# Seven-product scheme extended to the last chunk pair's second output half in the FFN, with its weight sums held in storage shared with T

A Trainium2 kernel in raw Bass, reviewed for correctness before it was run.

## The reference

~~~python
import jax
import jax.numpy as jnp
from jax import lax
import numpy as np
D_MODEL = 2048
BATCH = 1
SEQ = 256
DEPTH = 2
RET_HEAD_DIM = 256
RET_HEADS = (D_MODEL // 2) // RET_HEAD_DIM
RET_WIDTH = RET_HEADS * RET_HEAD_DIM
RET_CHUNK = 128
POOL_WINDOWS = (2, 4, 8, 16)
POOL_WIDTH = D_MODEL - RET_WIDTH
POOL_GROUP = POOL_WIDTH // len(POOL_WINDOWS)
EVEN_IN = 4 * RET_WIDTH + POOL_WIDTH
ATTN_HEAD_DIM = 64
ATTN_Q_HEADS = D_MODEL // ATTN_HEAD_DIM
ATTN_KV_HEADS = ATTN_Q_HEADS // 8
ATTN_GROUP = ATTN_Q_HEADS // ATTN_KV_HEADS
ATTN_Q_WIDTH = ATTN_Q_HEADS * ATTN_HEAD_DIM
ATTN_KV_WIDTH = ATTN_KV_HEADS * ATTN_HEAD_DIM
ODD_IN = ATTN_Q_WIDTH + 2 * ATTN_KV_WIDTH
WINDOW = 128
ATTN_BLOCK = 128
D_FF = 5632
CONV_WIDTH = 3
N_EVEN = (DEPTH + 1) // 2
N_ODD = DEPTH // 2
DEEPNORM_ALPHA = (2 * DEPTH) ** 0.25
DEEPNORM_BETA = (8 * DEPTH) ** -0.25
LN_EPS = 1e-5
kernel_name = 'hybrid_retention_pool_swa_sink_convffn'
def layer_norm(x, g, b):
    xf = x.astype(jnp.float32)
    mu = jnp.mean(xf, axis=-1, keepdims=True)
    var = jnp.mean(jnp.square(xf - mu), axis=-1, keepdims=True)
    return ((xf - mu) * lax.rsqrt(var + LN_EPS) * g + b).astype(x.dtype)
def head_norm(y):
    mu = jnp.mean(y, axis=-1, keepdims=True)
    var = jnp.mean(jnp.square(y - mu), axis=-1, keepdims=True)
    return (y - mu) * lax.rsqrt(var + LN_EPS)
def retention_chunkwise(q, k, v):
    B, S, H, dk = q.shape
    C = RET_CHUNK
    N = S // C
    log_gamma = jnp.log1p(-(2.0 ** (-5.0 - jnp.arange(H, dtype=jnp.float32))))
    qc = q.reshape(B, N, C, H, dk)
    kc = (k * dk ** -0.5).reshape(B, N, C, H, dk)
    vc = v.reshape(B, N, C, H, v.shape[-1])
    pos = jnp.arange(C, dtype=jnp.float32)
    diff = pos[:, None] - pos[None, :]
    decay_in = jnp.where(diff[None] >= 0,
                         jnp.exp(log_gamma[:, None, None] * jnp.maximum(diff, 0.0)[None]), 0.0)
    scores = jnp.einsum('bnihd,bnjhd->bnhij', qc, kc) * decay_in
    inner = jnp.einsum('bnhij,bnjhe->bnihe', scores, vc)
    zeta = jnp.exp(log_gamma[:, None] * (C - 1.0 - pos)[None, :])
    kv = jnp.einsum('bnjhd,hj,bnjhe->bnhde', kc, zeta, vc)
    chunk_decay = jnp.exp(log_gamma * C)[:, None, None]
    def step(state, kv_n):
        return state * chunk_decay + kv_n, state
    init = jnp.zeros((B, H, dk, vc.shape[-1]), jnp.float32)
    _, prev = lax.scan(step, init, jnp.moveaxis(kv, 1, 0))
    prev = jnp.moveaxis(prev, 0, 1)
    xi = jnp.exp(log_gamma[:, None] * (pos + 1.0)[None, :])
    cross = jnp.einsum('bnihd,bnhde,hi->bnihe', qc, prev, xi)
    return (inner + cross).reshape(B, S, H, vc.shape[-1])
def multiscale_pool(u, pool_w, pool_scale):
    B, S, _ = u.shape
    uf = u.astype(jnp.float32)
    cs = jnp.cumsum(uf, axis=1)
    t = jnp.arange(S)
    outs = []
    for gi, w in enumerate(POOL_WINDOWS):
        lo, hi = gi * POOL_GROUP, (gi + 1) * POOL_GROUP
        csg = cs[..., lo:hi]
        lagged = jnp.pad(csg, ((0, 0), (w, 0), (0, 0)))[:, :S]
        count = jnp.minimum(t + 1, w).astype(jnp.float32)[None, :, None]
        pooled = (csg - lagged) / count - uf[..., lo:hi]
        outs.append(pooled @ pool_w[gi].astype(jnp.float32))
    return (jnp.concatenate(outs, axis=-1) * pool_scale.astype(jnp.float32)).astype(u.dtype)
def retention_pool_mixer(x, w_in, pool_w, pool_scale, w_out):
    B, S, _ = x.shape
    h = x @ w_in
    q, k, v, g, u = jnp.split(h, [RET_WIDTH, 2 * RET_WIDTH, 3 * RET_WIDTH, 4 * RET_WIDTH], axis=-1)
    heads = lambda a: a.astype(jnp.float32).reshape(B, S, RET_HEADS, RET_HEAD_DIM)
    y = head_norm(retention_chunkwise(heads(q), heads(k), heads(v))).reshape(B, S, RET_WIDTH)
    y_ret = (jax.nn.silu(g.astype(jnp.float32)) * y).astype(x.dtype)
    y_pool = multiscale_pool(u, pool_w, pool_scale)
    return jnp.concatenate([y_ret, y_pool], axis=-1) @ w_out
def alibi_slopes(n):
    start = 2.0 ** (-8.0 / n)
    return start ** jnp.arange(1, n + 1, dtype=jnp.float32)
def with_prev_block(a):
    pad = [(0, 0), (1, 0)] + [(0, 0)] * (a.ndim - 2)
    prev = jnp.pad(a[:, :-1], pad)
    return jnp.concatenate([prev, a], axis=2)
def swa_sink_attention(x, w_qkv, b_qkv, sinks, w_out):
    B, S, _ = x.shape
    L = ATTN_BLOCK
    NB = S // L
    h = x @ w_qkv + b_qkv
    q, k, v = jnp.split(h, [ATTN_Q_WIDTH, ATTN_Q_WIDTH + ATTN_KV_WIDTH], axis=-1)
    q = q.reshape(B, NB, L, ATTN_KV_HEADS, ATTN_GROUP, ATTN_HEAD_DIM)
    kb = with_prev_block(k.reshape(B, NB, L, ATTN_KV_HEADS, ATTN_HEAD_DIM))
    vb = with_prev_block(v.reshape(B, NB, L, ATTN_KV_HEADS, ATTN_HEAD_DIM))
    scores = jnp.einsum('bnikgd,bnjkd->bnkgij', q, kb).astype(jnp.float32) * ATTN_HEAD_DIM ** -0.5
    i = jnp.arange(L)
    j = jnp.arange(2 * L)
    delta = L + i[:, None] - j[None, :]
    s_pos = jnp.arange(NB)[:, None] * L - L + j[None, :]
    valid = (delta >= 0)[None] & (delta < WINDOW)[None] & (s_pos >= 0)[:, None, :]
    slopes = alibi_slopes(ATTN_Q_HEADS).reshape(ATTN_KV_HEADS, ATTN_GROUP)
    bias = -slopes[:, :, None, None] * delta.astype(jnp.float32)
    scores = jnp.where(valid[None, :, None, None], scores + bias[None, None], -jnp.inf)
    sink = sinks.astype(jnp.float32).reshape(ATTN_KV_HEADS, ATTN_GROUP)[None, None, :, :, None, None]
    m = jnp.maximum(jnp.max(scores, axis=-1, keepdims=True), sink)
    p = jnp.exp(scores - m)
    probs = p / (jnp.sum(p, axis=-1, keepdims=True) + jnp.exp(sink - m))
    o = jnp.einsum('bnkgij,bnjkd->bnikgd', probs.astype(vb.dtype), vb)
    return o.reshape(B, S, ATTN_Q_WIDTH) @ w_out
def conv_glu_ffn(x, w_in, conv_w, conv_b, w_out):
    S = x.shape[1]
    h = x @ w_in
    hp = jnp.pad(h, ((0, 0), (CONV_WIDTH - 1, 0), (0, 0)))
    hc = conv_b + hp[:, 0:S] * conv_w[0]
    for kk in range(1, CONV_WIDTH):
        hc = hc + hp[:, kk:kk + S] * conv_w[kk]
    gate, val = jnp.split(hc, 2, axis=-1)
    return (jax.nn.gelu(gate, approximate=False) * val) @ w_out
def setup_inputs(seed: int = 0) -> dict:
    key = jax.random.key(seed)
    ks = jax.random.split(key, 16)
    def nrm(k, shape, scale):
        return jax.random.normal(k, shape, jnp.float32) * scale
    return {
        'x': nrm(ks[0], (BATCH, SEQ, D_MODEL), 1.0),
        'ln_gain': 1.0 + nrm(ks[1], (DEPTH, 2, D_MODEL), 0.02),
        'ln_bias': nrm(ks[2], (DEPTH, 2, D_MODEL), 0.02),
        'even_w_in': nrm(ks[3], (N_EVEN, D_MODEL, EVEN_IN), D_MODEL ** -0.5),
        'pool_w': nrm(ks[4], (N_EVEN, len(POOL_WINDOWS), POOL_GROUP, POOL_GROUP), POOL_GROUP ** -0.5),
        'pool_scale': 1.0 + nrm(ks[5], (N_EVEN, POOL_WIDTH), 0.1),
        'even_w_out': nrm(ks[6], (N_EVEN, D_MODEL, D_MODEL), DEEPNORM_BETA * D_MODEL ** -0.5),
        'attn_w_qkv': nrm(ks[7], (N_ODD, D_MODEL, ODD_IN), D_MODEL ** -0.5),
        'attn_b_qkv': nrm(ks[8], (N_ODD, ODD_IN), 0.02),
        'attn_sinks': nrm(ks[9], (N_ODD, ATTN_Q_HEADS), 0.5),
        'attn_w_out': nrm(ks[10], (N_ODD, ATTN_Q_WIDTH, D_MODEL), DEEPNORM_BETA * ATTN_Q_WIDTH ** -0.5),
        'ffn_w_in': nrm(ks[11], (DEPTH, D_MODEL, 2 * D_FF), D_MODEL ** -0.5),
        'ffn_conv_w': nrm(ks[12], (DEPTH, CONV_WIDTH, 2 * D_FF), CONV_WIDTH ** -0.5),
        'ffn_conv_b': nrm(ks[13], (DEPTH, 2 * D_FF), 0.02),
        'ffn_w_out': nrm(ks[14], (DEPTH, D_FF, D_MODEL), DEEPNORM_BETA * D_FF ** -0.5),
    }
def reference(x, ln_gain, ln_bias, even_w_in, pool_w, pool_scale, even_w_out,
              attn_w_qkv, attn_b_qkv, attn_sinks, attn_w_out,
              ffn_w_in, ffn_conv_w, ffn_conv_b, ffn_w_out):
    for layer in range(DEPTH):
        li = layer // 2
        if layer % 2 == 0:
            mix = retention_pool_mixer(x, even_w_in[li], pool_w[li], pool_scale[li], even_w_out[li])
        else:
            mix = swa_sink_attention(x, attn_w_qkv[li], attn_b_qkv[li], attn_sinks[li], attn_w_out[li])
        x = layer_norm(DEEPNORM_ALPHA * x + mix, ln_gain[layer, 0], ln_bias[layer, 0])
        ffn = conv_glu_ffn(x, ffn_w_in[layer], ffn_conv_w[layer], ffn_conv_b[layer], ffn_w_out[layer])
        x = layer_norm(DEEPNORM_ALPHA * x + ffn, ln_gain[layer, 1], ln_bias[layer, 1])
    return x
_drawn_inputs = setup_inputs
def setup_inputs(seed=0):
    import zlib
    import numpy as np
    out = dict(_drawn_inputs(seed))
    spreads = {}
    factors = {'attn_b_qkv': 8.0, 'attn_sinks': 5.103, 'ffn_conv_b': 6.075}
    for name, (base, spread) in spreads.items():
        noise = np.random.default_rng([zlib.crc32(name.encode()), seed]).standard_normal(out[name].shape)
        drawn = base * np.exp(spread * noise) if base else spread * noise
        out[name] = jnp.asarray(drawn.astype(out[name].dtype))
    for name, factor in factors.items():
        out[name] = (out[name] * factor).astype(out[name].dtype)
    return out
~~~

## The kernel before

This version passed the check below.

Parts that the change does not touch are left out, as marked.

~~~python
from contextlib import ExitStack
import numpy as np
import concourse.bass as bass
from concourse import mybir
F32 = mybir.dt.float32
F32R = mybir.dt.float32r
ALU = mybir.AluOpType
ACT = mybir.ActivationFunctionType
AX_X = mybir.AxisListType.X
P = 128
SEQ, D = 256, 2048
TOK = SEQ // P
KT = D // P
COLS = 512
GK = 4
KG = KT // GK
NCH = D // COLS
D_FF = 5632
FC = D_FF // COLS
FT = 2 * D_FF // P
TPC = COLS // P
CONV = 3
ALPHA = 4 ** 0.25
EPS = 1e-5
RH, RD = 4, 256
RW = RH * RD
WINDOWS = (2, 4, 8, 16)
AH, AD, KVH = 32, 64, 4
PAIRS = AH // 2
MASKED = -1e37
CONSTS = 16 * 14
HALO = max(WINDOWS)
U_CHUNKS = (6, 7)
U_BANKS = {6: (0, 1, 2, 3), 7: (6, 7, 2, 3)}
U_HALVES = {6: (1, 0), 7: (0, 1)}
ARENA = 14864
FORM_WORDS = 6144
RING = 6
HI_LEAD, LO_LEAD = 4, 3
EVEN_COLS = [0, 512, 1024, 1536, 2048, 2560, 4096, 4608, 3072, 3584]
EVEN_OUT_KG = [2, 3, 0, 1]
ODD_COLS = [2048, 0, 512, 1024, 1536]
ODD_OUT_ORDER = [(0, 0), (1, 0), (0, 1), (1, 1), (0, 2), (1, 2), (2, 0), (2, 1), (0, 3), (1, 3), (2, 2), (2, 3)] + \
                [(3, kg) for kg in range(KG)]
ODD_OUT_BANKS = [0, 2, 4, 0]
ODD_OUT_ENDS = {9: 0, 10: 1, 12: 2}
S_EVEN_IN = 0
S_EVEN_OUT = S_EVEN_IN + len(EVEN_COLS) * KG
S_FFN0 = S_EVEN_OUT + NCH * KG
DUOS = FC // 2
PRODUCTS = 7
G_AT, V_AT, Q_AT, C_AT = [0] * FC, [0] * FC, [0] * DUOS, [0] * DUOS
FFN_GROUPS = 0
def place(table, i, n):
    global FFN_GROUPS
    table[i] = FFN_GROUPS
    FFN_GROUPS += n
for chunk in (0, 1):
    place(G_AT, chunk, KG)
    place(V_AT, chunk, KG)
for duo in range(DUOS):
    place(G_AT, 2 * duo + 2, KG)
    place(V_AT, 2 * duo + 2, KG)
    place(Q_AT, duo, PRODUCTS)
    if 2 * duo + 3 < FC:
        place(G_AT, 2 * duo + 3, KG)
        place(V_AT, 2 * duo + 3, KG)
    place(C_AT, duo, PRODUCTS if duo < DUOS - 1 else KG)
TAIL_AT = FFN_GROUPS
FFN_GROUPS += NCH
S_ODD_IN = S_FFN0 + FFN_GROUPS
S_ODD_OUT = S_ODD_IN + len(ODD_COLS) * KG
S_FFN1 = S_ODD_OUT + NCH * KG
S_END = S_FFN1 + FFN_GROUPS
S_FFN = [S_FFN0, S_FFN1]
SUM_12, W_11, SUM_24, W_22, SUM_124, W_21, SUM_ALL = range(PRODUCTS)
SUM_PLACES = {SUM_12: 1, SUM_124: 0, SUM_ALL: 1}
SUM_COUNTS = {SUM_12: 1, SUM_24: 2, SUM_124: 3, SUM_ALL: 4}
QUADS = [(l, p, n) for l in range(2) for p in range(DUOS) for n in ((0, 1) if p < DUOS - 1 else (0,))]
QUAD_AT = [S_FFN[l] + (Q_AT[p] if n == 0 else C_AT[p]) for l, p, n in QUADS]
SUMS = {s + i: (i, 4 * k + n) for k, s in enumerate(QUAD_AT) for i, n in SUM_COUNTS.items()}
SLOT_OF = [s for s in range(S_END) if s not in SUMS or SUMS[s][0] == SUM_24]
LOAD_OF = {s: i for i, s in enumerate(SLOT_OF)}
FORMS = 8
X_11, X_21, D_3, X_12, X_22, D_1, D_2, D_4 = range(FORMS)
FORM_ENDS = [FORMS * l + (FORMS - 1) * ((DUOS - 1) * l + p) for l in range(2) for p in range(DUOS)] + [2 * (FORMS - 1) * (DUOS - 1) + 2 * FORMS]
FORM_AT = {X_12: 0, X_22: 1, D_1: 2, D_2: 3, D_3: 4, D_4: 5}
READS = 9
FILL_X, FILL_RET, FILL_LN0, FILL_LN1, FILL_ATT, FILL_LN2 = 0, 8, 12, 20, 28, 36
FILL_LN = [FILL_LN0, FILL_LN1, FILL_LN2]
ATT_FILLS = 8
ATT_FILL_AT = {-7: [0], -5: [1], 0: [2, 3], 1: [4], 3: [5], 5: [6], 7: [7]}
FIRST_STEPS = [(0, 6), (0, 0), (0, 7), (0, 1), (0, 5), (0, 2), (0, 3), (1, 4), (1, 0), (1, 5), (1, 1), (1, 2), (1, 3),
               (2, 0), (2, 1), (2, 4), (2, 5), (2, 2), (2, 3), (3, 0), (3, 1), (3, 2), (3, 3), (3, 4), (3, 5)]
ENDS = 3
END_TURNS = {6: 0, 8: 1, 11: 2}
HALVES_BY = [1, 4, 5, 8]
# ... lines 98 to 101 left out
TP_EVEN = 0
TP_FFN0 = TP_EVEN + 12
TP_ODD = TP_FFN0 + 4 * FC
TP_FFN1 = TP_ODD + 1 + KT // 2
TP_FFN = [TP_FFN0, TP_FFN1]
RET_AT = 24
PARAMS_AT = 19
POOL_AT = 32
ATT_AT = S_ODD_IN + 2 * KG
BURSTS = PAIRS + 3
# ... lines 112 to 114 left out
def build_trunk(nc, x, ln_gain, ln_bias, even_w_in, pool_w, pool_scale, even_w_out, attn_w_qkv, attn_b_qkv,
# ... lines 116 to 118 left out
    w_even_in, w_even_out = tiled(even_w_in[0]), tiled(even_w_out[0])
    w_qkv, w_att_out = tiled(attn_w_qkv[0]), tiled(attn_w_out[0])
    w_ffn_in = [tiled(ffn_w_in[l]) for l in range(2)]
    w_ffn_out = [tiled(ffn_w_out[l]) for l in range(2)]
    x_t = x[0].rearrange("(a p) d -> p a d", p=P)
    out_t = out[0].rearrange("(a p) d -> p a d", p=P)
    with ExitStack() as ctx:
        sb = lambda name, shape, dt=F32: ctx.enter_context(nc.sbuf_tensor(name, shape, dt))
        sem = lambda name: ctx.enter_context(nc.semaphore(name))
        T = sb("T", [P, KT, 2 * SEQ], F32R)
        with nc.sbuf_tensor("w_lo", [P, RING, GK, COLS], F32R) as w_lo:
            pass
        raw = sb("raw", [P, RING, GK, COLS])
        w_hi = sb("w_hi", [P, RING, GK, COLS], F32R)
        with nc.sbuf_tensor("pw", [P, 4, 2, 256], F32) as pw:
            pass
        gT = sb("gT", [P, TPC, 2 * SEQ], F32R)
        ident = sb("ident", [P, P])
        taps = sb("taps", [P, 8, FT])
# ... lines 138 to 144 left out
        with nc.sbuf_tensor("forms", [P, FORMS - 2, TPC, 2, P], F32R) as forms:
            with nc.sbuf_tensor("sum_lo", [P, 2, GK, COLS], F32R) as sum_lo:
# ... lines 147 to 185 left out
        S = take(2, 2, 3 * P)
        PT = take(2, 3 * P)
# ... lines 188 to 204 left out
        ps = ctx.enter_context(nc.psum_tensor("ps", [P, 8, COLS], F32))
# ... lines 206 to 285 left out
        pool_step = sem("pool_step")
        dve_step = sem("dve_step")
        block = ctx.enter_context(nc.Block())
        ret_bank, mix_bank = 4, 5
        first_banks = (4, 6)
        att_tiles = lambda j: (gT if j < 2 else T)[:, 2 * j:2 * j + 2]
        q_bank = lambda c: 4 if c == 0 else 0
        last_bank = lambda n: (4 + 2 * n) % 8
        tokens = lambda n: half[:, n % 2].rearrange("p t n -> p (t n)")
        def raw_at(s):
            if s in LOAD_OF:
                return raw[:, LOAD_OF[s] % RING]
            return lnp[:, SUM_PLACES[SUMS[s][0]]].rearrange("p (k n) -> p k n", k=GK)
        def lo_at(s):
            return w_lo[:, LOAD_OF[s] % RING] if s in LOAD_OF else sum_lo[:, SUM_PLACES[SUMS[s][0]]]
        def landed(s):
            return raw_landed[LOAD_OF[s] % RING], 16 * (LOAD_OF[s] // RING + 1)
        def form_at(f):
            if f in FORM_AT:
                return forms[:, FORM_AT[f]]
            flat = gT[:].rearrange("p t n -> p (t n)")[:, 1024 * f:1024 * f + 1024]
            return flat.rearrange("p (t h n) -> p t h n", t=TPC, h=2)
        def form_value(f):
            if f == D_3:
                return diff
            g, a = {X_11: (0, 0), D_2: (0, 0), X_21: (0, 1), D_1: (0, 1), X_12: (1, 0), D_4: (1, 0), X_22: (1, 1)}[f]
            return gated[:, g, :, P * a:P * a + P]
        def forms_of(p):
            return [f for f in range(FORMS) if f != X_21 or p == DUOS - 1]
        def form_count(l, p, f):
            return FORM_ENDS[DUOS * l + p] + forms_of(p).index(f) + 1
        def ffn_counts(l):
            return S_FFN[l], TP_FFN[l], (2 + NCH) * l
        @block.sync
        def _(sp):
            def load(s, source):
                i = LOAD_OF[s]
                if i >= RING:
                    sp.wait_ge(used, SLOT_OF[i - RING] + 1)
                sp.dma_start(raw[:, i % RING], source).then_inc(raw_landed[i % RING], 16)
            def load_params(m):
                l, which = divmod(m, 2)
# ... lines 328 to 336 left out
            def hidden(l, s, c, value):
                for kg in range(KG):
                    load(s + kg, w_ffn_in[l][:, GK * kg:GK * kg + GK, cols(c * COLS + value * D_FF)])
            def out_block(l, s, c, n):
                load(s, w_ffn_out[l][:, GK * c:GK * c + GK, cols(n * COLS)])
            def ffn(l):
                base = S_FFN[l]
                def chunk(c):
                    hidden(l, base + G_AT[c], c, 0)
                    hidden(l, base + V_AT[c], c, 1)
                def quad_blocks(p, n, q):
                    out_block(l, q + W_11, 2 * p, 2 * n)
                    out_block(l, q + SUM_24, 2 * p, 2 * n + 1)
                    out_block(l, q + W_22, 2 * p + 1, 2 * n + 1)
                    out_block(l, q + W_21, 2 * p + 1, 2 * n)
                chunk(0)
                chunk(1)
                for p in range(DUOS):
                    a, b = 2 * p, 2 * p + 1
                    chunk(a + 2)
                    quad_blocks(p, 0, base + Q_AT[p])
                    if b + 2 < FC:
                        chunk(b + 2)
                        quad_blocks(p, 1, base + C_AT[p])
                    else:
                        for i in range(KG):
                            out_block(l, base + C_AT[p] + i, (a, b)[i % 2], 2 + i // 2)
                for n in range(NCH):
                    if n == 2:
                        sp.wait_ge(used, base + Q_AT[DUOS - 1] + PRODUCTS)
                        load_params(2 * l + 1)
                    out_block(l, base + TAIL_AT + n, FC - 1, n)
            for n in range(NCH):
                if n == 0:
                    sp.dma_start(xres[:, :, cols(0, 256)], x_t[:, :, cols(0, 256)]).then_inc(x_first, 16)
                    for k in range(GK):
# ... lines 373 to 429 left out
            for n, done, count in ((2, last_second, 1), (0, last_quarter, 1), (3, last_second, 2), (1, last_second, 3)):
                c = slice(COLS * n, COLS * n + COLS)
                sp.wait_ge(done, count)
                sp.dma_start(out_t[:, 1, c], xres[:, 1, c]).then_inc(stored, 16)
            sp.wait_ge(stored, 16 * 6)
        @block.gpsimd
        def _(pool):
# ... lines 437 to 441 left out
            for i, n in enumerate((2, 3)):
                c = slice(COLS * n, COLS * n + COLS)
                pool.wait_ge(last_normed, i + 1)
                pool.wait_ge(last_first, 1)
                nc.gpsimd.tensor_tensor(xres[:, 0, c], xres[:, 0, c], lnp[:, 0, c], ALU.mult).then_inc(pool_step, 1)
                pool.wait_ge(pool_step, i + 1)
                nc.gpsimd.tensor_tensor(xres[:, 0, c], xres[:, 0, c], lnp[:, 1, c], ALU.add).then_inc(last_scaled, 1)
        @block.scalar
        def _(act):
            def high(s):
                if s >= S_END:
                    return
                if s in SUMS:
                    act.wait_ge(summed, SUMS[s][1])
                else:
                    act.wait_ge(*landed(s))
                if s >= RING:
                    act.wait_ge(used, s - RING + 1)
                nc.scalar.activation(w_hi[:, s % RING], raw_at(s), ACT.Copy).then_inc(hi_ready, 1)
            def high_piece(s, k):
                if s > 1 or k == GK - 1:
# ... lines 463 to 479 left out
            def scale_gain(m):
                act.wait_ge(lnp_landed, 32 * (m + 1))
                nc.scalar.activation(lnp[:, 0], lnp[:, 0], ACT.Copy, scale=ALPHA).then_inc(gain_ready, 1)
            def norm_high(m, u):
                n = FILL_LN[m] + u
# ... lines 485 to 578 left out
            def feed_forward(l):
                base, tp, _ = ffn_counts(l)
                gp = 2 * FC * l
                def kind_halves(c, value, bank, ended):
                    for q in range(2):
                        act.wait_ge(conv_done, 4 * (FC * l + c) + 2 * value + q - 1)
                        halves(tp + 4 * c + 2 * value + q, bank + 2 * q, ended)
                def chunk_gelu(c, q):
                    gelu(4 * (FC * l + c) + q + 1, q)
                def first_taps(c, value):
                    to = gated[:, c % 2] if value else conv_g
                    for q in range(2):
                        act.wait_ge(added, tp + 4 * c + 2 * value + q + 1)
                        if value and c >= 2:
                            act.wait_ge(form_ready, FORM_ENDS[DUOS * l + (c - 2) // 2 + 1])
                        elif c >= 1:
                            act.wait_ge(gated_out, gp + 2 * (c - 1) + q + 1)
# ... lines 596 to 603 left out
                def form_high(p, f):
# ... lines 605 to 608 left out
                    else:
                        act.wait_ge(formed, 4 * (DUOS * l + p) + (D_3, D_1, D_2, D_4).index(f) + 1)
                    nc.scalar.activation(form_at(f)[:, :, 0], form_value(f), ACT.Copy).then_inc(form_hi, 1)
                def gated_high(q):
                    act.wait_ge(gated_out, gp + 2 * (FC - 1) + q + 1)
                    nc.scalar.activation(T[:, 2 * q:2 * q + 2, 0:SEQ], gated[:, 0, 2 * q:2 * q + 2], ACT.Copy) \
                        .then_inc(g_hi, 1)
# ... lines 616 to 647 left out
                for p in range(DUOS):
# ... lines 649 to 677 left out
                    if b < FC:
# ... lines 679 to 684 left out
                        for j in range(KG):
                            high(s + j + HI_LEAD)
                            if j in (1, 2):
                                chunk_gelu(b, j - 1)
                        s = base + C_AT[p]
                        kind_halves(b, 1, 0, s)
                        for j in range(PRODUCTS):
                            high(s + j + HI_LEAD)
                s = base + C_AT[DUOS - 1]
                for j in range(KG + 2):
                    high(s + j + HI_LEAD)
                    if j in (1, 2):
                        gated_high(j - 1)
                    if j == 3:
                        scale_gain(2 * l + 1)
            feed_forward(0)
            def attention(s):
                b = s - 1 - ATT_AT
                if 0 <= b - 2 < PAIRS:
                    act.wait_ge(att_turned, b - 1)
                    nc.scalar.activation(PT, ps[:, 6:8, 0:3 * P], ACT.Copy).then_inc(att_pt, 1)
                for j in ATT_FILL_AT.get(s - S_ODD_OUT, ()):
                    act.wait_ge(att_out, 2 * j + 2)
# ... lines 708 to 754 left out
        def _(dve):
            own = Count()
            vec = nc.vector
            def chain(ins):
                own.n += 1
                ins.then_inc(dve_step, 1)
                dve.wait_ge(dve_step, own.n)
            def low(s):
                if s >= S_END:
                    return
# ... lines 765 to 789 left out
            def add_mixed(at, bank):
                return vec.scalar_tensor_tensor(at, ps[:, bank], 1.0 / ALPHA, at, ALU.mult, ALU.add)
            def add_chunk(n, bank, count_in, done=None):
                c = slice(COLS * n, COLS * n + COLS)
                add_mixed(xres[:, :, c], slice(bank, bank + 2)).then_inc(count_in, 1)
                if done is not None:
                    dve.wait_ge(count_in, done)
                    for a in range(TOK):
                        vec.bn_stats(stats[:, a, n], xres[:, a, c])
            def add_half(a, n, bank, count_in=None):
                c = slice(COLS * n, COLS * n + COLS)
                ins = add_mixed(xres[:, a, c], bank)
# ... lines 802 to 828 left out
            def norm_low(m, u):
# ... lines 830 to 832 left out
                vec.tensor_tensor(T[:, GK * q:GK * q + GK, SEQ + P * a:SEQ + P * a + P],
                                  ps[:, fill_bank(n)].rearrange("p (t n) -> p t n", t=GK),
                                  T[:, GK * q:GK * q + GK, P * a:P * a + P].bitcast(F32), ALU.subtract) \
                    .then_inc(t_ready, 1)
            def first_half_norm(m, between):
                inverse_root(m, 0, [columns(0)])
                norm_quarter(0)
# ... lines 840 to 902 left out
            for s in range(1, S_EVEN_OUT):
# ... lines 904 to 925 left out
                if 0 <= hd < RH:
# ... lines 927 to 929 left out
                    if hd == RH - 1:
# ... lines 931 to 933 left out
                        chain(ins)
                        vec.tensor_scalar(r_std[:], r_mv[:, :, 1:2], EPS, None, ALU.add).then_inc(var_ready, 1)
                if s == RET_AT + 7:
                    dve.wait_ge(std_ready, 1)
# ... lines 938 to 970 left out
            def feed_forward(l):
# ... lines 972 to 983 left out
                def gate_pair(c, q):
                    convolve(c, 0, q, conv_g)
                def value_pair(c, q):
                    to = gated[:, c % 2]
                    convolve(c, 1, q, to)
                    dve.wait_ge(conv_done, 4 * (FC * l + c) + 2 + q + 1)
                    dve.wait_ge(gelu_out, gp + 2 * c + q + 1)
                    vec.tensor_tensor(to[:, 2 * q:2 * q + 2], to[:, 2 * q:2 * q + 2], conv_g[:, 2 * q:2 * q + 2],
                                      ALU.mult).then_inc(gated_out, 1)
                def gated_low(q):
                    dve.wait_ge(g_hi, 2 * l + q + 1)
                    vec.tensor_tensor(T[:, 2 * q:2 * q + 2, SEQ:2 * SEQ], gated[:, 0, 2 * q:2 * q + 2],
# ... lines 996 to 1001 left out
                def first_forms(p):
                    dve.wait_ge(gated_out, gp + 4 * p + 2)
                    vec.tensor_tensor(diff, form_value(X_11), form_value(X_21), ALU.subtract).then_inc(formed, 1)
                    for f in forms_of(p)[:-5]:
                        form_low(p, f)
# ... lines 1007 to 1019 left out
                def last_forms(p):
                    for f in (D_1, D_2, D_4):
                        form_low(p, f)
                def first_weight_sum(q):
                    dve.wait_ge(*landed(q + W_11))
                    dve.wait_ge(*landed(q + SUM_24))
                    vec.tensor_tensor(raw_at(q + SUM_12), raw_at(q + W_11), raw_at(q + SUM_24), ALU.add) \
                        .then_inc(summed, 1)
                def weight_sums(q):
                    dve.wait_ge(*landed(q + W_22))
                    vec.tensor_tensor(raw_at(q + SUM_24), raw_at(q + SUM_24), raw_at(q + W_22), ALU.add) \
                        .then_inc(summed, 1)
                    dve.wait_ge(summed, 4 * QUAD_AT.index(q) + 1)
                    vec.tensor_tensor(raw_at(q + SUM_124), raw_at(q + SUM_12), raw_at(q + W_22), ALU.add) \
                        .then_inc(summed, 1)
                def last_weight_sum(q):
                    dve.wait_ge(*landed(q + W_21))
                    dve.wait_ge(summed, 4 * QUAD_AT.index(q) + 3)
                    vec.tensor_tensor(raw_at(q + SUM_ALL), raw_at(q + SUM_124), raw_at(q + W_21), ALU.add) \
                        .then_inc(summed, 1)
                def take_product(q, bank, a, n, sign, before=0):
                    k = QUAD_AT.index(q)
                    n += 2 * QUADS[k][2]
                    c = slice(COLS * n, COLS * n + COLS)
                    if before:
                        dve.wait_ge(quad_read, READS * k + before)
                    vec.scalar_tensor_tensor(xres[:, a, c], ps[:, bank], sign / ALPHA, xres[:, a, c],
                                             ALU.mult, ALU.add).then_inc(quad_read, 1)
                def gate_and_sums(s, c, bank, q):
                    kind_sums(c, 0, bank)
                    low(s + LO_LEAD)
                    gate_pair(c, 0)
                    first_weight_sum(q)
                    gate_pair(c, 1)
                    weight_sums(q)
                    low(s + 1 + LO_LEAD)
                    low(s + 2 + LO_LEAD)
                    low(s + 3 + LO_LEAD)
                def quad(s, x):
                    low(s + LO_LEAD)
                    dve.wait_ge(used, s + 1)
                    take_product(s, x, 1, 1, -1.0)
                    last_weight_sum(s)
                    low(s + 1 + LO_LEAD)
                    dve.wait_ge(used, s + 2)
                    take_product(s, x + 1, 0, 0, 1.0)
                    low(s + 2 + LO_LEAD)
                    dve.wait_ge(used, s + 3)
                    take_product(s, x + 3, 1, 1, -1.0, 1)
                    low(s + 3 + LO_LEAD)
                    dve.wait_ge(used, s + 4)
                    take_product(s, x, 0, 1, -1.0)
                    low(s + 4 + LO_LEAD)
                    dve.wait_ge(used, s + 5)
                    take_product(s, x + 1, 0, 1, -1.0, 4)
                    take_product(s, x + 1, 1, 0, 1.0)
                    take_product(s, x + 1, 1, 1, -1.0, 3)
                    dve.wait_ge(used, s + 6)
                    take_product(s, x + 2, 0, 0, 1.0, 2)
                    dve.wait_ge(used, s + 7)
# ... lines 1080 to 1100 left out
                for p in range(DUOS):
# ... lines 1102 to 1109 left out
                        low(s + j + LO_LEAD)
                        if j < 2:
                            value_pair(a - 1, j)
                        if j == 2:
                            second_forms(p)
                        if j == 3:
                            last_forms(p)
                    gate_and_sums(base + V_AT[a], a, 0, base + Q_AT[p])
                    kind_sums(a, 1, 4)
                    quad(base + Q_AT[p], 0)
                    if b < FC:
                        s = base + G_AT[b]
                        for j in range(KG):
                            low(s + j + LO_LEAD)
                            if j < 2:
                                value_pair(a, j)
                        gate_and_sums(base + V_AT[b], b, 4, base + C_AT[p])
                        kind_sums(b, 1, 0)
                        quad(base + C_AT[p], 4)
                tail, c = base + TAIL_AT, FC - 1
                s = base + C_AT[DUOS - 1]
                for j in range(KG):
                    if j < 2:
                        value_pair(c, j)
                    low(s + j + LO_LEAD)
                    if j == 1:
                        gated_low(0)
                    if j == 2:
                        gated_low(1)
                        dve.wait_ge(used, s + 2)
                        add_chunk(2, 4, ffn_added)
                dve.wait_ge(used, tail)
                add_chunk(3, 6, ffn_added)
                low(tail + LO_LEAD)
                m, out0, s1 = 2 * l + 1, outs + 2, tail + NCH
                def last_piece_added(i):
                    c = slice(3 * COLS + 256 * i, 3 * COLS + 256 * i + 256)
                    if i == 0:
                        dve.wait_ge(last_piece, 1)
                    else:
                        dve.wait_ge(used, s1)
                    vec.scalar_tensor_tensor(xres[:, 1, c], ps[:, last_bank(3) + 1 - i, 0:256], 1.0 / ALPHA,
                                             xres[:, 1, c], ALU.mult, ALU.add).then_inc(ffn_added, 1)
                    dve.wait_ge(ffn_added, out0 + NCH + i)
                    return vec.bn_stats(stats[:, 1, NCH - 1 + i], xres[:, 1, c])
                def last_rescaled(q):
                    vec.scalar_tensor_tensor(xres[:, 1, columns(q)], xres[:, 1, columns(q)], last_rstd[:],
                                             lnp[:, 1, columns(q)], ALU.mult, ALU.add).then_inc(last_second, 1)
                low(s1)
                dve.wait_ge(used, s1 - ENDS)
                add_chunk(0, last_bank(0), ffn_added, out0 + 1)
                for n in range(1, NCH):
                    dve.wait_ge(last_half, HALVES_BY[m] - NCH + 1 + n)
                    ins = add_half(0, n, last_bank(n))
                    if n == 1 and l == 0:
                        low(s1 + 1)
                    if n == 1 and l == 1:
                        dve.wait_ge(gain_ready, m + 1)
                        vec.tensor_tensor(xres[:, 1, columns(0)], xres[:, 1, columns(0)], lnp[:, 0, columns(0)],
                                          ALU.mult).then_inc(last_gained, 1)
                chain(ins)
                def second_half(n):
                    dve.wait_ge(used, s1 - NCH + 1 + n)
                    return add_half(1, n, last_bank(n) + 1, (ffn_added, out0 + 1 + n))
                if l == 0:
# ... lines 1175 to 1277 left out
        def _(pe):
            mm = nc.tensor.matmul
            def ready(s):
                pe.wait_ge(lo_ready, s + 1)
            def turned_mm(s, kg, k, bank, j):
# ... lines 1283 to 1285 left out
                return mm(ps[:, bank, 0:SEQ], lo_at(s)[:, k, c], T[:, t, 0:SEQ], start=False,
                          stop=kg == KG - 1 and k == GK - 1)
            def turned_block(s, kg, banks, waits=()):
                def long_products():
                    for j in range(TPC):
                        if waits and j % 2 == 0:
                            pe.wait_ge(*waits[j // 2])
                        for k in range(GK):
                            ins = mm(ps[:, banks[j]], w_hi[:, s % RING, k, P * j:P * j + P], T[:, GK * kg + k],
# ... lines 1295 to 1308 left out
                return long_products()
            def plain_tile(s, src, first_tile, bank, a, start, stop, c=slice(0, COLS), only=None):
                n = c.stop - c.start
                for k in range(GK) if only is None else (only,):
# ... lines 1313 to 1342 left out
            def first_step(s, k):
# ... lines 1344 to 1347 left out
                if t == 0:
                    pe.wait_ge(x_landed[0], 16)
                    turn_pair(FILL_X + 1, 1, xres)
                ready(s) if last else pe.wait_ge(first_lo, (GK - 1) * s + k + 1)
                for j in range(TPC):
                    ins = mm(ps[:, j, 0:SEQ], w_lo[:, s, k, P * j:P * j + P], T[:, t, 0:SEQ], start=False, stop=False)
                return ins
            def start_chunk():
# ... lines 1356 to 1374 left out
                for kg in range(2, KG):
                    for part in range(2):
# ... lines 1377 to 1379 left out
                        for k in (2 * part, 2 * part + 1):
                            pe.wait_ge(first_lo, (GK - 1) * kg + k + 1) if k < GK - 1 else ready(kg)
                            ins = turned_step(kg, kg, k)
                    ins.then_inc(used, 1)
# ... lines 1384 to 1457 left out
            for s in range(KG, S_EVEN_OUT):
# ... lines 1459 to 1471 left out
                elif c in U_CHUNKS:
                    waits = ((vug_out, 1), (vug_out, 2)) if c == 6 else ((added, 8), (added, 9))
                    ins = turned_block(s, kg, U_BANKS[c], waits if kg == 0 else ())
                else:
                    for a in range(TOK):
# ... lines 1477 to 1552 left out
            def last_block(s):
# ... lines 1554 to 1556 left out
                plain_tile(s, T, 0, bank, 1, True, True, c=slice(256, 512)).then_inc(used, 1)
            def last_rows(summed):
                bank = last_bank(0)
                pe.wait_ge(last_gained, 1)
                pe.wait_ge(ffn_added, summed + 1)
                mm(ps[:, bank], ident[:], xres[:, 1, 0:COLS], start=True, stop=False)
                pe.wait_ge(mean_diag, 1)
                mm(ps[:, bank], diag_mean, lnp[:, 0, 0:COLS], start=False, stop=False)
                pe.wait_ge(std_diag, 1)
                mm(ps[:, bank], diag_std, lnp[:, 1, 0:COLS], start=False, stop=True).then_inc(last_mixed, 1)
            def form_product(s, f, bank, start, stop=True, more=False):
                for k in range(GK):
                    x_hi, x_lo = form_at(f)[:, k, 0], form_at(f)[:, k, 1]
# ... lines 1570 to 1574 left out
            def feed_forward(l):
                base, tp, outs = ffn_counts(l)
                token_halves(base, 2 * l)
                def turn_gate():
# ... lines 1579 to 1583 left out
                    ins.then_inc(gate_turned, 1)
                def hidden(at, bank, waits=(), gate=False):
                    s = base + at
                    for kg in range(KG):
                        if kg == 1 and gate:
                            turn_gate()
                        ready(s + kg)
                        turned_block(s + kg, kg, range(bank, bank + TPC), waits if kg == 0 else ()).then_inc(used, 1)
                def evicted(c, value):
                    n = tp + 4 * c + 2 * value
                    return (added, n + 1), (added, n + 2)
                def quad(s, x, p, waits):
                    r = READS * QUAD_AT.index(s)
                    pe.wait_ge(form_ready, FORM_ENDS[DUOS * l + p + 1])
                    pe.wait_ge(*waits[1])
                    ready(s)
                    form_product(s + SUM_12, D_1, x, True).then_inc(used, 1)
                    ready(s + W_11)
                    form_product(s + W_11, X_11, x + 1, True).then_inc(used, 1)
                    ready(s + SUM_24)
                    form_product(s + SUM_24, D_3, x + 3, True).then_inc(used, 1)
                    ready(s + W_22)
                    pe.wait_ge(quad_read, r + 1)
                    form_product(s + W_22, D_4, x, False, more=True).then_inc(used, 1)
                    ready(s + SUM_124)
                    pe.wait_ge(quad_read, r + 2)
                    form_product(s + SUM_124, D_2, x + 1, False, more=True).then_inc(used, 1)
                    ready(s + W_21)
                    form_product(s + W_21, X_12, x + 2, True).then_inc(used, 1)
                    ready(s + SUM_ALL)
                    pe.wait_ge(quad_read, r + 3)
                    form_product(s + SUM_ALL, X_22, x + 3, False, more=True).then_inc(used, 1)
                def pair_output(p, x, waits):
                    for i in range(KG):
                        s, bank = base + C_AT[p] + i, x + 2 * (i // 2)
                        ready(s)
                        if i % 2 == 0:
                            pe.wait_ge(*waits[i // 2])
                        for a, f in enumerate(((X_11, X_21), (X_12, X_22))[i % 2]):
                            ins = form_product(s, f, bank + a, i % 2 == 0, i % 2 == 1)
                        ins.then_inc(used, 1)
                hidden(V_AT[0], 4, gate=True)
                hidden(G_AT[1], 0, evicted(0, 0))
                hidden(V_AT[1], 4, evicted(0, 1))
                for p in range(DUOS):
                    a, b, q = 2 * p + 2, 2 * p + 3, base + Q_AT[p]
                    r = READS * QUAD_AT.index(q)
                    hidden(G_AT[a], 0, evicted(a - 1, 0 if p == 0 else 1))
                    hidden(V_AT[a], 4, evicted(1, 1) if p == 0 else ((quad_read, r - 2), (quad_read, r)))
                    quad(q, 0, p, evicted(a, 0))
                    waits = ((quad_read, r + 7), (quad_read, r + READS))
                    if b < FC:
                        hidden(G_AT[b], 4, evicted(a, 1))
                        hidden(V_AT[b], 0, waits)
                        quad(base + C_AT[p], 4, p, evicted(b, 0))
                    else:
                        pair_output(p, 4, evicted(a, 1))
                s, c = base + TAIL_AT, FC - 1
                pe.wait_ge(g_ready, 2 * l + 2)
                pe.wait_ge(ffn_added, outs + 1)
                ready(s)
                for a in range(TOK):
                    ins = plain_tile(s, T, 0, last_bank(0) + a, a, True, True)
                ins.then_inc(used, 1)
                pe.wait_ge(ffn_added, outs + 2)
                ends = [(s + n, T, 0, last_bank(n), True, True) for n in range(1, NCH)]
                ends_first(ends, True)
                if l == 0:
                    ends_second(ends, 1)
                else:
                    ends_second(ends[:-1], None)
                    last_block(ends[-1][0])
                    last_rows(outs + 2)
            feed_forward(0)
            def turn_keys():
                pe.wait_ge(half_out, TP_ODD + 1)
                for t in range(2):
                    for a in range(TOK):
                        ins = nc.tensor.transpose(ps[:, 2, SEQ * t + P * a:SEQ * t + P * a + P],
                                                  half[:, TP_ODD % 2, a, P * t:P * t + P], ident[:])
                ins.then_inc(key_turned, 1)
            def burst(b):
# ... lines 1666 to 1702 left out
            for s in range(S_ODD_IN + KG, S_ODD_OUT):
                c, kg = divmod(s - S_ODD_IN - KG, KG)
                ready(s)
                waits = ()
                if kg == 0 and c == 1:
                    waits = ((added, TP_ODD + 1), (akv_ready, 1))
                elif kg == 0 and c >= 2:
                    waits = ((added, TP_ODD + 1 + 2 * (c - 1) + 1), (added, TP_ODD + 1 + 2 * (c - 1) + 2))
                turned_block(s, kg, range(q_bank(c), q_bank(c) + TPC), waits).then_inc(used, 1)
                if s == S_ODD_IN + KG:
                    turn_keys()
# ... lines 1714 to 1735 left out
_INS = ["x", "ln_gain", "ln_bias", "even_w_in", "pool_w", "pool_scale", "even_w_out", "attn_w_qkv", "attn_b_qkv",
# ... lines 1737 to 1754 left out
def kernel(**inputs):
# ... lines 1756 to 1759 left out
    for name in _INS:
        a = np.ascontiguousarray(inputs[name])
        arrays[name] = a
        args.append(nc.dram_tensor(name, a.shape, mybir.dt.from_np(a.dtype), kind="ExternalInput").ap())
    for name, a in shape_tables().items():
        arrays[name] = a
        args.append(nc.dram_tensor(name, a.shape, F32, kind="ExternalInput").ap())
    args.append(nc.dram_tensor("out", (1, SEQ, D), F32, kind="ExternalOutput").ap())
# ... lines 1768 to 1771 left out
~~~

## The change

The feed-forward output projection multiplies pairs of hidden chunks by 2x2 weight blocks using seven products instead of eight, except in the last pair's second half, which used direct products. This change makes that half a seven-product quad too, so `pair_output`, the extra form `X_21` and the two extra `add_chunk` calls go away. No hidden groups separate the last two quads, and `lnp` is being refilled with norm parameters, so the last quad's sums get their own buffers, `late_sums` and `late_lo`. These reuse the space of `T`, whose FFN input is no longer needed by then.

~~~diff
--- before.py
+++ after.py
@@ -64,9 +64,9 @@
     place(Q_AT, duo, PRODUCTS)
     if 2 * duo + 3 < FC:
         place(G_AT, 2 * duo + 3, KG)
         place(V_AT, 2 * duo + 3, KG)
-    place(C_AT, duo, PRODUCTS if duo < DUOS - 1 else KG)
+    place(C_AT, duo, PRODUCTS)
 TAIL_AT = FFN_GROUPS
 FFN_GROUPS += NCH
 S_ODD_IN = S_FFN0 + FFN_GROUPS
 S_ODD_OUT = S_ODD_IN + len(ODD_COLS) * KG
@@ -75,16 +75,17 @@
 S_FFN = [S_FFN0, S_FFN1]
 SUM_12, W_11, SUM_24, W_22, SUM_124, W_21, SUM_ALL = range(PRODUCTS)
 SUM_PLACES = {SUM_12: 1, SUM_124: 0, SUM_ALL: 1}
 SUM_COUNTS = {SUM_12: 1, SUM_24: 2, SUM_124: 3, SUM_ALL: 4}
-QUADS = [(l, p, n) for l in range(2) for p in range(DUOS) for n in ((0, 1) if p < DUOS - 1 else (0,))]
+QUADS = [(l, p, n) for l in range(2) for p in range(DUOS) for n in range(2)]
 QUAD_AT = [S_FFN[l] + (Q_AT[p] if n == 0 else C_AT[p]) for l, p, n in QUADS]
 SUMS = {s + i: (i, 4 * k + n) for k, s in enumerate(QUAD_AT) for i, n in SUM_COUNTS.items()}
+LATE = [4 * k for k, (l, p, n) in enumerate(QUADS) if p == DUOS - 1 and n == 1]
 SLOT_OF = [s for s in range(S_END) if s not in SUMS or SUMS[s][0] == SUM_24]
 LOAD_OF = {s: i for i, s in enumerate(SLOT_OF)}
 FORMS = 8
 X_11, X_21, D_3, X_12, X_22, D_1, D_2, D_4 = range(FORMS)
-FORM_ENDS = [FORMS * l + (FORMS - 1) * ((DUOS - 1) * l + p) for l in range(2) for p in range(DUOS)] + [2 * (FORMS - 1) * (DUOS - 1) + 2 * FORMS]
+FORM_ENDS = [(FORMS - 1) * i for i in range(2 * DUOS + 1)]
 FORM_AT = {X_12: 0, X_22: 1, D_1: 2, D_2: 3, D_3: 4, D_4: 5}
 READS = 9
 FILL_X, FILL_RET, FILL_LN0, FILL_LN1, FILL_ATT, FILL_LN2 = 0, 8, 12, 20, 28, 36
 FILL_LN = [FILL_LN0, FILL_LN1, FILL_LN2]
@@ -124,8 +125,12 @@
     out_t = out[0].rearrange("(a p) d -> p a d", p=P)
     with ExitStack() as ctx:
         sb = lambda name, shape, dt=F32: ctx.enter_context(nc.sbuf_tensor(name, shape, dt))
         sem = lambda name: ctx.enter_context(nc.semaphore(name))
+        with nc.sbuf_tensor("late_sums", [P, 2, GK, COLS], F32) as late_sums:
+            pass
+        with nc.sbuf_tensor("late_lo", [P, 2, GK, COLS], F32R) as late_lo:
+            pass
         T = sb("T", [P, KT, 2 * SEQ], F32R)
         with nc.sbuf_tensor("w_lo", [P, RING, GK, COLS], F32R) as w_lo:
             pass
         raw = sb("raw", [P, RING, GK, COLS])
@@ -291,14 +296,22 @@
         att_tiles = lambda j: (gT if j < 2 else T)[:, 2 * j:2 * j + 2]
         q_bank = lambda c: 4 if c == 0 else 0
         last_bank = lambda n: (4 + 2 * n) % 8
         tokens = lambda n: half[:, n % 2].rearrange("p t n -> p (t n)")
+        def is_late(s):
+            i, count = SUMS[s]
+            return count - SUM_COUNTS[i] in LATE
         def raw_at(s):
             if s in LOAD_OF:
                 return raw[:, LOAD_OF[s] % RING]
-            return lnp[:, SUM_PLACES[SUMS[s][0]]].rearrange("p (k n) -> p k n", k=GK)
+            place = SUM_PLACES[SUMS[s][0]]
+            if is_late(s):
+                return late_sums[:, place]
+            return lnp[:, place].rearrange("p (k n) -> p k n", k=GK)
         def lo_at(s):
-            return w_lo[:, LOAD_OF[s] % RING] if s in LOAD_OF else sum_lo[:, SUM_PLACES[SUMS[s][0]]]
+            if s in LOAD_OF:
+                return w_lo[:, LOAD_OF[s] % RING]
+            return (late_lo if is_late(s) else sum_lo)[:, SUM_PLACES[SUMS[s][0]]]
         def landed(s):
             return raw_landed[LOAD_OF[s] % RING], 16 * (LOAD_OF[s] // RING + 1)
         def form_at(f):
             if f in FORM_AT:
@@ -310,13 +323,13 @@
                 return diff
             g, a = {X_11: (0, 0), D_2: (0, 0), X_21: (0, 1), D_1: (0, 1), X_12: (1, 0), D_4: (1, 0), X_22: (1, 1)}[f]
             return gated[:, g, :, P * a:P * a + P]
         def forms_of(p):
-            return [f for f in range(FORMS) if f != X_21 or p == DUOS - 1]
+            return [f for f in range(FORMS) if f != X_21]
         def form_count(l, p, f):
             return FORM_ENDS[DUOS * l + p] + forms_of(p).index(f) + 1
         def ffn_counts(l):
-            return S_FFN[l], TP_FFN[l], (2 + NCH) * l
+            return S_FFN[l], TP_FFN[l], NCH * l
         @block.sync
         def _(sp):
             def load(s, source):
                 i = LOAD_OF[s]
@@ -356,12 +369,9 @@
                     chunk(a + 2)
                     quad_blocks(p, 0, base + Q_AT[p])
                     if b + 2 < FC:
                         chunk(b + 2)
-                        quad_blocks(p, 1, base + C_AT[p])
-                    else:
-                        for i in range(KG):
-                            out_block(l, base + C_AT[p] + i, (a, b)[i % 2], 2 + i // 2)
+                    quad_blocks(p, 1, base + C_AT[p])
                 for n in range(NCH):
                     if n == 2:
                         sp.wait_ge(used, base + Q_AT[DUOS - 1] + PRODUCTS)
                         load_params(2 * l + 1)
@@ -690,13 +700,13 @@
                         kind_halves(b, 1, 0, s)
                         for j in range(PRODUCTS):
                             high(s + j + HI_LEAD)
                 s = base + C_AT[DUOS - 1]
-                for j in range(KG + 2):
+                for j in range(PRODUCTS + 2):
                     high(s + j + HI_LEAD)
-                    if j in (1, 2):
-                        gated_high(j - 1)
-                    if j == 3:
+                    if j in (2, 3):
+                        gated_high(j - 2)
+                    if j == PRODUCTS - 1:
                         scale_gain(2 * l + 1)
             feed_forward(0)
             def attention(s):
                 b = s - 1 - ATT_AT
@@ -1044,8 +1054,14 @@
                     if before:
                         dve.wait_ge(quad_read, READS * k + before)
                     vec.scalar_tensor_tensor(xres[:, a, c], ps[:, bank], sign / ALPHA, xres[:, a, c],
                                              ALU.mult, ALU.add).then_inc(quad_read, 1)
+                def late_weight_sums():
+                    first_weight_sum(base + C_AT[DUOS - 1])
+                    weight_sums(base + C_AT[DUOS - 1])
+                def gated_lows():
+                    gated_low(0)
+                    gated_low(1)
                 def gate_and_sums(s, c, bank, q):
                     kind_sums(c, 0, bank)
                     low(s + LO_LEAD)
                     gate_pair(c, 0)
@@ -1054,9 +1070,9 @@
                     weight_sums(q)
                     low(s + 1 + LO_LEAD)
                     low(s + 2 + LO_LEAD)
                     low(s + 3 + LO_LEAD)
-                def quad(s, x):
+                def quad(s, x, between=None):
                     low(s + LO_LEAD)
                     dve.wait_ge(used, s + 1)
                     take_product(s, x, 1, 1, -1.0)
                     last_weight_sum(s)
@@ -1066,8 +1082,10 @@
                     low(s + 2 + LO_LEAD)
                     dve.wait_ge(used, s + 3)
                     take_product(s, x + 3, 1, 1, -1.0, 1)
                     low(s + 3 + LO_LEAD)
+                    if between is not None:
+                        between()
                     dve.wait_ge(used, s + 4)
                     take_product(s, x, 0, 1, -1.0)
                     low(s + 4 + LO_LEAD)
                     dve.wait_ge(used, s + 5)
@@ -1115,9 +1133,9 @@
                         if j == 3:
                             last_forms(p)
                     gate_and_sums(base + V_AT[a], a, 0, base + Q_AT[p])
                     kind_sums(a, 1, 4)
-                    quad(base + Q_AT[p], 0)
+                    quad(base + Q_AT[p], 0, late_weight_sums if b == FC else None)
                     if b < FC:
                         s = base + G_AT[b]
                         for j in range(KG):
                             low(s + j + LO_LEAD)
@@ -1126,23 +1144,13 @@
                         gate_and_sums(base + V_AT[b], b, 4, base + C_AT[p])
                         kind_sums(b, 1, 0)
                         quad(base + C_AT[p], 4)
                 tail, c = base + TAIL_AT, FC - 1
-                s = base + C_AT[DUOS - 1]
-                for j in range(KG):
-                    if j < 2:
-                        value_pair(c, j)
-                    low(s + j + LO_LEAD)
-                    if j == 1:
-                        gated_low(0)
-                    if j == 2:
-                        gated_low(1)
-                        dve.wait_ge(used, s + 2)
-                        add_chunk(2, 4, ffn_added)
-                dve.wait_ge(used, tail)
-                add_chunk(3, 6, ffn_added)
+                value_pair(c, 0)
+                value_pair(c, 1)
+                quad(base + C_AT[DUOS - 1], 4, gated_lows)
                 low(tail + LO_LEAD)
-                m, out0, s1 = 2 * l + 1, outs + 2, tail + NCH
+                m, out0, s1 = 2 * l + 1, outs, tail + NCH
                 def last_piece_added(i):
                     c = slice(3 * COLS + 256 * i, 3 * COLS + 256 * i + 256)
                     if i == 0:
                         dve.wait_ge(last_piece, 1)
@@ -1156,8 +1164,9 @@
                     vec.scalar_tensor_tensor(xres[:, 1, columns(q)], xres[:, 1, columns(q)], last_rstd[:],
                                              lnp[:, 1, columns(q)], ALU.mult, ALU.add).then_inc(last_second, 1)
                 low(s1)
                 dve.wait_ge(used, s1 - ENDS)
+                dve.wait_ge(quad_read, READS * (QUAD_AT.index(base + C_AT[DUOS - 1]) + 1))
                 add_chunk(0, last_bank(0), ffn_added, out0 + 1)
                 for n in range(1, NCH):
                     dve.wait_ge(last_half, HALVES_BY[m] - NCH + 1 + n)
                     ins = add_half(0, n, last_bank(n))
@@ -1612,17 +1621,8 @@
                     form_product(s + W_21, X_12, x + 2, True).then_inc(used, 1)
                     ready(s + SUM_ALL)
                     pe.wait_ge(quad_read, r + 3)
                     form_product(s + SUM_ALL, X_22, x + 3, False, more=True).then_inc(used, 1)
-                def pair_output(p, x, waits):
-                    for i in range(KG):
-                        s, bank = base + C_AT[p] + i, x + 2 * (i // 2)
-                        ready(s)
-                        if i % 2 == 0:
-                            pe.wait_ge(*waits[i // 2])
-                        for a, f in enumerate(((X_11, X_21), (X_12, X_22))[i % 2]):
-                            ins = form_product(s, f, bank + a, i % 2 == 0, i % 2 == 1)
-                        ins.then_inc(used, 1)
                 hidden(V_AT[0], 4, gate=True)
                 hidden(G_AT[1], 0, evicted(0, 0))
                 hidden(V_AT[1], 4, evicted(0, 1))
                 for p in range(DUOS):
@@ -1636,25 +1636,26 @@
                         hidden(G_AT[b], 4, evicted(a, 1))
                         hidden(V_AT[b], 0, waits)
                         quad(base + C_AT[p], 4, p, evicted(b, 0))
                     else:
-                        pair_output(p, 4, evicted(a, 1))
+                        quad(base + C_AT[p], 4, p, evicted(a, 1))
                 s, c = base + TAIL_AT, FC - 1
                 pe.wait_ge(g_ready, 2 * l + 2)
-                pe.wait_ge(ffn_added, outs + 1)
+                r = READS * (QUAD_AT.index(base + C_AT[DUOS - 1]) + 1)
+                pe.wait_ge(quad_read, r - 2)
                 ready(s)
                 for a in range(TOK):
                     ins = plain_tile(s, T, 0, last_bank(0) + a, a, True, True)
                 ins.then_inc(used, 1)
-                pe.wait_ge(ffn_added, outs + 2)
+                pe.wait_ge(quad_read, r)
                 ends = [(s + n, T, 0, last_bank(n), True, True) for n in range(1, NCH)]
                 ends_first(ends, True)
                 if l == 0:
                     ends_second(ends, 1)
                 else:
                     ends_second(ends[:-1], None)
                     last_block(ends[-1][0])
-                    last_rows(outs + 2)
+                    last_rows(outs)
             feed_forward(0)
             def turn_keys():
                 pe.wait_ge(half_out, TP_ODD + 1)
                 for t in range(2):
~~~

## The check

The check is the build for the chip, then a run in the instruction-level simulator with its race detector on. The run must end, and the outputs must be finite and agree with the reference within bounds. The ways it can end:

A. it passes
B. a data race: two accesses to the same memory (SBUF, PSUM or DRAM) that nothing orders, a PSUM bank conflict among them
C. a semaphore race: a wait that different increments can meet, or an increment or clear that is not ordered with a wait and can change what the wait sees
D. deadlock or hang: instructions wait on each other for ever, whether the build finds the cycle, the simulator stops, or the run times out
E. NaN or inf turns up in an output or on the way
F. wrong values: finite, but they differ from the reference by more than the check allows
G. a read of memory that was never written or still holds another tile's data, or an access out of bounds
H. the build refuses the kernel: no space, an operand or instruction that the hardware rules do not allow, or a check of the builder such as low-precision accumulation
I. the chip stops the program with an error

## The review, before the run

**Storage of the late sums (highest risk).** `late_sums` and `late_lo` are each opened and closed with `pass` directly before `T = sb("T", ...)`. This is the idiom by which `w_lo` shares `raw` and `pw` shares `gT`. With a stack allocator growing upward, both cover the first 2·4·512 words of `T`, that is `T[:, 0:8]`. Place 0 (`SUM_124`) is `T[:, 0:4]`. Place 1 (`SUM_12`, `SUM_ALL`) is `T[:, 4:8]`.

- Old input in `T`: `late_weight_sums` runs after `dve.wait_ge(used, s + 3)` of the Q quad. PE has then finished every `hidden` group, so this is safe.
- `late_lo` over `late_sums`: the `low` of `SUM_12` follows both sums that read or produce it. `last_weight_sum` rewrites place 1 after `dve.wait_ge(used, s + 1)`, when PE has read that low part. Safe.
- The tail's gated chunk: `gated_high` writes `T[:, 2 * q:2 * q + 2, 0:SEQ]` and `gated_low` writes the other half. Together they fill `T[:, 0:4]`, which is exactly place 0.

Let s = `base + C_AT[4]`. PE reads `lo_at(s + 4)`, place 0, in the `SUM_124` product, and that read is finished only at `used >= s + 5`. ACT calls `gated_high(0)` at j = 2, right after `high(s + 6)`. That call guarantees only `summed >= 4k + 4` and `used >= s + 1`. `gated_high` itself waits only on `gated_out`, which the two `value_pair` calls before the quad have already raised.

DVE issues `low(s + 4)`, which reads and writes place 0, after the `summed` increment that releases ACT. So ACT's write to `T[:, 0:2, 0:256]` is unordered against that DVE instruction and against the PE read. `gated_high(1)` has only `used >= s + 2`. `gated_lows` runs after `used >= s + 3`, so DVE also overwrites place 0 without knowing that PE has finished group s + 4. An ordering wait would need `used >= s + 5`, and none is shown. If the race went unnoticed, the low part of `SUM_124` or the tail's activations would be corrupted.

The only escape is an allocator growing downward, which would put the buffers in `T[:, 8:16]`. `FORM_WORDS`, which equals the size of `forms`, looks like a skip past the arena's start and suggests upward growth.

**Counts.**
- `summed`: Q's `last_weight_sum` precedes `between`, so the late quad's four increments follow in order. Safe.
- `form_ready`: seven forms per pair, `FORM_ENDS` = 7i with 11 entries. `[:-5]` leaves `X_11`, `D_3`. Consistent.
- `ffn_added`: chunk 0 gives out0 + 1 and the second halves follow. The last pieces give out0 + 4 and + 5, matching `out0 + NCH + i`. `last_rows(outs)` waits for outs + 1. Consistent.
- Lows: Q ends at s + 2, the C quad covers s + 3 to tail + 2, then `low(tail + LO_LEAD)`. Highs reach tail + 5 as before.

**PSUM.** The C quad uses banks 4 to 7 after `evicted(a, 1)`. Seven takes (`r - 2`) free banks 4 and 5 for tail block 0, and nine free 6 and 7. Safe.

**xres.** The new `quad_read` wait before `add_chunk(0, ...)` orders DVE's own updates. Safe.

**Deadlock.** Loads of C + 1 to C + 3 need at most `used >= Q + 2`, and DVE already waited for Q + 3. `gated_high(1)` needs the first tail load, released at `used >= Q + 4`. No cycle found.

**lnp.** `load_params` waits for the end of the Q quad, and the late sums no longer use `lnp`. Safe.

Least trust: place 0 of the late buffers against `gated_high` and `gated_lows`.

A 0.14, B 0.72, C 0.02, D 0.03, E 0.01, F 0.05, G 0.01, H 0.01, I 0.01
Forecast: B.

## The result

The version read memory that it had not written, or went out of bounds.

~~~text
RuntimeError: Attempt to read data for sbuf tensor late_lo (id: 7) accessed memory that's potentially conflicting with
  - T (line 127, 
~~~

## The repair

A later version passed the same check. Against the failing version:

~~~diff
--- before.py
+++ after.py
@@ -120,22 +120,23 @@
     w_even_in, w_even_out = tiled(even_w_in[0]), tiled(even_w_out[0])
     w_qkv, w_att_out = tiled(attn_w_qkv[0]), tiled(attn_w_out[0])
     w_ffn_in = [tiled(ffn_w_in[l]) for l in range(2)]
     w_ffn_out = [tiled(ffn_w_out[l]) for l in range(2)]
     x_t = x[0].rearrange("(a p) d -> p a d", p=P)
     out_t = out[0].rearrange("(a p) d -> p a d", p=P)
     with ExitStack() as ctx:
         sb = lambda name, shape, dt=F32: ctx.enter_context(nc.sbuf_tensor(name, shape, dt))
         sem = lambda name: ctx.enter_context(nc.semaphore(name))
-        with nc.sbuf_tensor("late_sums", [P, 2, GK, COLS], F32) as late_sums:
-            pass
-        with nc.sbuf_tensor("late_lo", [P, 2, GK, COLS], F32R) as late_lo:
-            pass
+        with nc.sbuf_tensor("front_rows", [P, KT // 2, 2 * SEQ], F32R):
+            with nc.sbuf_tensor("late_sums", [P, 2, GK, COLS], F32) as late_sums:
+                pass
+            with nc.sbuf_tensor("late_lo", [P, 2, GK, COLS], F32R) as late_lo:
+                pass
         T = sb("T", [P, KT, 2 * SEQ], F32R)
         with nc.sbuf_tensor("w_lo", [P, RING, GK, COLS], F32R) as w_lo:
             pass
         raw = sb("raw", [P, RING, GK, COLS])
         w_hi = sb("w_hi", [P, RING, GK, COLS], F32R)
         with nc.sbuf_tensor("pw", [P, 4, 2, 256], F32) as pw:
             pass
         gT = sb("gT", [P, TPC, 2 * SEQ], F32R)
         ident = sb("ident", [P, P])
~~~

## Why

The last quad's sums share bytes with a part of `T` that the tail rewrites before the quad has finished.

**Addresses.** `late_sums` and `late_lo` are opened and closed just before `T = sb("T", [P, KT, 2 * SEQ], F32R)`. Each therefore begins where `T` begins. Each holds 2·4·512 = 4096 words per partition, which covers `T[:, 0:8]`. Place 0 is `T[:, 0:4]`, and `SUM_PLACES` gives place 0 to `SUM_124`. The tail puts its gated chunk in the same rows: `gated_high` writes `T[:, 2 * q:2 * q + 2, 0:SEQ]` and `gated_low` writes `T[:, 2 * q:2 * q + 2, SEQ:2 * SEQ]`. For q = 0 and 1 that fills `T[:, 0:4]`.

**Order.** Let s be `base + C_AT[DUOS - 1]`.

- DVE computes the low part of `SUM_124` in `low(s + 1 + LO_LEAD)`, that is `low(s + 4)`, after `used >= s + 1` and `last_weight_sum(s)`.
- ACT reaches `gated_high(0)` at j = 2, after `high(s + 6)`. That high waits for `summed` from `last_weight_sum` and for `used >= s + 1`. `gated_high` adds only a wait on `gated_out`, which both `value_pair` calls raised before the quad.
- DVE runs `gated_lows` through `between`, after `used >= s + 3`.
- PE reads place 0 of `late_lo` in `form_product(s + SUM_124, ...)`. That is the fifth product, and it is done only at `used >= s + 5`.

`gated_high(0)` may thus run with up to three products still ahead of the read. Once it has written through `T`, part of place 0 holds data of `T`. A PE read through `late_lo` then meets bytes of another tensor. This agrees with the message, which has a read of `late_lo` "potentially conflicting with" `T`.

Place 1, `T[:, 4:8]`, is outside the rows that the gated stores touch.

**The repair.** The enclosing `with nc.sbuf_tensor("front_rows", [P, KT // 2, 2 * SEQ], F32R)` reserves 8·512 = 4096 words while the two late buffers are placed. They move to words 4096 to 8191, which is `T[:, 8:16]` and ends exactly at the end of `T`. The gated chunk stays in `T[:, 0:4]`, so the late buffers and the gated chunk share no byte any longer.

This is a cure and does not merely silence the check. No wait was added, and none is needed for these accesses, because the addresses are disjoint. The old contents of `T[:, 8:16]` are dead by then: `late_weight_sums` follows `dve.wait_ge(used, s + 3)` of the Q quad, and PE's last `hidden` group precedes that quad. The deeper indentation of the two `with` lines is part of the same move, and the diff holds nothing else.

**Not settled.** The message is cut off and names no instruction. It does not tell whether `gated_high` or `gated_low` made the conflicting write, nor in which layer. An alternative would be to keep the addresses and make both gated stores wait for `used >= s + 5`; this was not run.

## On a chip

Yes, by the code: nothing orders the gated stores after PE's read of `SUM_124`'s low part, so PE could multiply by gated activations in place of the weight's low part, and a late `low(s + 4)` could overwrite the tail's activations. The Trainium skill's "Trainium Architecture — The Big Picture" says that engines run in parallel and that unsynchronised access to the same memory is a real hazard. No chip run is shown.

## The review in hindsight

The review found the cause: place 0 of the late buffers against `gated_high` and `gated_lows`, with the right counts (`used >= s + 1` and `used >= s + 3` against the needed `used >= s + 5`). It chose letter B, and the result was G, which it gave 0.01.

The slip came after "is unordered against that DVE instruction and against the PE read". The review stopped at "unordered" and did not ask which order the run would probably take, or how the simulator would see it. `gated_high(0)` is released with up to three products ahead of PE's read, so the write through `T` coming first was a likely order. The two accesses also go through differently named tensors on the same bytes, and here the simulator refused the read through `late_lo` because bytes of it belonged to `T`, as the message shows. Its words "If the race went unnoticed" looked only at wrong values.

Its doubt about the direction of allocation was fair. The repair fits upward growth: reserving the front half of `T` moved the buffers out of the way.

## What to carry to other kernels

When a scratch buffer is laid over a dead tensor, list every later write to that tensor by row until the scratch buffer's last read or write, not only the old data's last read. Compare the semaphore value each such write waits for with the value that marks that last access. If an overwrite through the other name can come well before the read, this simulator may report a read of another tensor's bytes before any data race. Here, moving the scratch to rows that nothing else reads or writes in that span removed the conflict without another wait; the first later write to the new rows has to be checked in the same way.
